# A change to a kernel

A Trainium2 kernel in Tile for eight cores. Each change is traced through the code before it is run; then its result is given, and at the end why.

## The inputs

From the reference program:

~~~python
D_MODEL = 2048
BATCH = 1
SEQ = 1024
DEPTH = 1
CTX_LEN = 256
GRID_W = 64
D_MIX = D_MODEL
D_RWKV = D_MIX // 2
D_POOL = D_MIX - D_RWKV
HEAD_DIM = 64
N_HEADS = D_RWKV // HEAD_DIM
N_DIR = 2
LORA_W = 64
LORA_A = 64
POOL_WINDOWS = (2, 4, 8, 16)
N_POOL_GROUPS = len(POOL_WINDOWS)
POOL_GROUP = D_POOL // N_POOL_GROUPS
N_SHIFT = 3 * D_RWKV + N_DIR * (LORA_W + LORA_A)
O_G_RWKV = N_SHIFT
O_POOL = O_G_RWKV + D_RWKV
O_G_POOL = O_POOL + D_POOL
D_IN = O_G_POOL + D_POOL
RMS_EPS = 1e-6
LNX_EPS = 64e-5
kernel_name = "hybrid_rwkv7_pool_parallel_heads"
_first_inputs = setup_float32
_narrow_inputs = setup_float32
~~~

The reference program's inputs, by name, type and shape, before any split over the cores:

~~~text
x: bfloat16 [1, 1024, 2048]
c: bfloat16 [1, 2048]
ctx: bfloat16 [1, 256, 2048]
c_ctx: bfloat16 [2048]
norm_g: bfloat16 [1, 2048]
w_ada: bfloat16 [1, 2048, 6144]
b_ada: bfloat16 [1, 6144]
w_in: bfloat16 [1, 2048, 6400]
shift_mu: bfloat16 [1, 2, 3328]
w0: bfloat16 [1, 2, 1024]
w_up: bfloat16 [1, 2, 64, 1024]
a0: bfloat16 [1, 2, 1024]
a_up: bfloat16 [1, 2, 64, 1024]
k_k: bfloat16 [1, 1024]
k_a: bfloat16 [1, 1024]
r_k: bfloat16 [1, 16, 64]
lnx_g: bfloat16 [1, 1024]
lnx_b: bfloat16 [1, 1024]
w_pool: bfloat16 [1, 4, 256, 256]
pool_scale: bfloat16 [1, 1024]
w_out: bfloat16 [1, 2048, 2048]
final_g: bfloat16 [2048]
~~~

## The kernel

This version passes the check below. Parts that the changes do not touch are left out, as marked.

~~~python
import numpy as np
import ml_dtypes
from concourse import bass, mybir
BF = mybir.dt.bfloat16
F32 = mybir.dt.float32
ACTF = mybir.ActivationFunctionType
ALU = mybir.AluOpType
NB = ml_dtypes.bfloat16
KAP = float(np.exp(-0.5))
GROUPS = [list(range(8))]
O_LORA = 3072
O_G = 3328
# ... lines 13 to 31 left out
def _consts():
    eye = np.eye(128, dtype=np.float32)
# ... lines 34 to 41 left out
    for d in (0, 1):
        st = up_s if d == 0 else up_s.T
        inc = up_i if d == 0 else up_i.T
# ... lines 45 to 49 left out
    cst = np.concatenate([eye, i64, bd, cm, mask, ones2], 1)
    pools = []
    for w in (2, 4, 8, 16):
# ... lines 53 to 57 left out
        m -= np.eye(64)
        pools.append(np.kron(np.eye(2), m))
    return cst.astype(NB), np.stack(pools).astype(NB).reshape(4 * 128, 128)
C_EYE, C_I64, C_BD, C_CM, C_MASK, C_ON2, C_END = 0, 128, 192, 320, 448, 832, 834
def kernel(tc, ins, outs):
# ... lines 63 to 67 left out
    pid = nc.partition_id()
    from contextlib import ExitStack
    es = ExitStack()
    with es:
        big = es.enter_context(tc.sbuf_pool(name="big", bufs=1))
# ... lines 73 to 84 stand in the diff
                    inst.ins, dep.ins.name, mybir.DependencyInfo(mybir.DependencyClass.Sync, mybir.DependencyReason.DATA), reason="order"
                )
        KB = 1024
        XT = [big.tile([128, 8, 8, 160], BF, name=f"XT{i}", offset=20 * KB * i) for i in range(2)]
        WOFF = {6: 40, 7: 44, 1: 48, 2: 52, 0: 56, 3: 60, 4: 64, 5: 68}
        W = {b: big.tile([128, 16, 128], BF, name=f"W{b}", offset=o * KB) for b, o in WOFF.items() if o < 56}
        def wtile(b):
            W[b] = big.tile([128, 16, 128], BF, name=f"W{b}", offset=WOFF[b] * KB)
        WADA = big.tile([128, 16, 2, 256], BF, name="WADA", offset=72 * KB)
        Z_SCP, Z_DW, Z_PT, Z_AR, Z_WT, Z_RAW = 72 * KB, 87 * KB, 92 * KB, 98 * KB + 512, 118 * KB + 512, 128 * KB + 512
        xo = big.tile([128, 2048], BF, name="xo", offset=Z_AR)
        xc = big.tile([128, 2048], BF, name="xc", offset=Z_AR + 4 * KB)
        xn = big.tile([128, 2048], BF, name="xn", offset=Z_AR + 8 * KB)
        XO = [big.tile([128, 8, 160], BF, name=f"XO{i}", offset=Z_AR + 12 * KB + 2560 * i) for i in range(2)]
        junk = big.tile([128, 2048], BF, name="junk", offset=Z_WT)
        LG = big.tile([128, 8, 2, 160], BF, name="LG", offset=Z_WT + 4 * KB)
        nc.sync.dma_start(out=xo[:], in_=ins["x"][0, :, :])
        nc.sync.dma_start(out=xc[0:32, :], in_=ins["ctx"][0, :, :])
        cst = sb.tile([128, C_END], BF, name="cst")
        nc.scalar.dma_start(out=cst[:], in_=cst_d[:, :])
        eye = cst[:, C_EYE : C_EYE + 128]
        i64 = cst[:, C_I64 : C_I64 + 64]
        bdones = cst[:, C_BD : C_BD + 128]
# ... lines 108 to 131 left out
        bada = sb.tile([2, 3, 256], BF, name="bada")
        nc.scalar.dma_start(
            out=bada[:],
            in_=ins["b_ada"][:, :].rearrange("o (j c) -> o j c", j=3)[:, :, bass.ds(pid * 256, 256)].to_broadcast([2, 3, 256]),
        )
        VT = {}
        def vtrans(vr, n, nm):
            vps = psum([128, 64], "pj", BF)
            nc.tensor.transpose(vps[:, 0:n], vr[0:n, :], eye[0:n, 0:n])
            V = sb.tile([128, 64], F32, name="V" + nm)
            nc.vector.tensor_copy(V[:, 0:n], vps[:, 0:n])
            VT[nm] = V
        def col(name, j=0, n=1):
            nm, b = row[name]
            return VT[nm][:, b + j : b + j + n]
        def wada(j, dst):
            return nc.sync.dma_start(
                out=dst, in_=ins["w_ada"][0, :, bass.ds(pid * 256 + 2048 * j, 256)].rearrange("(k p) c -> p k c", p=128)
            )
        def wload(blk, eng=None):
            off = {1: 1024, 2: 2048, 0: 0, 3: O_G, 4: O_GP}
            if blk >= 6:
                sl = slice(O_LORA + 128 * (blk - 6), O_LORA + 128 * (blk - 5))
            else:
                sl = bass.ds(pid * 128 + off[blk], 128)
            return (eng or nc.sync).dma_start(out=W[blk][:], in_=ins["w_in"][0, :, sl].rearrange("(k p) c -> p k c", p=128))
# ... lines 158 to 164 stand in the diff
        for src, P in ((xo, 128), (xc, 32)):
            ss = tp.tile([128, 1], F32, name="ss", tag="ss")
            nc.scalar.activation(junk[0:P, :], src[0:P, :], ACTF.Square, accum_out=ss[0:P, :])
            nc.vector.tensor_scalar(out=ss[0:P, :], in0=ss[0:P, :], scalar1=1.0 / 2048, scalar2=1e-6, op0=ALU.mult, op1=ALU.add)
            rs = tp.tile([128, 1], F32, name="rs", tag="rs")
            nc.gpsimd.tensor_tensor(out=rs[0:P, :], in0=ss[0:P, :], in1=ph[0:P, 0:1], op=ALU.pow)
            rss.append(rs)
        vr2, n2 = vecs(
            [
                (
                    "mu",
                    ins["shift_mu"][0, :, 0:3072].rearrange("m (j c) -> m j c", j=3)[:, :, bass.ds(pid * 128, 128)],
# ... lines 177 to 192 left out
        xot = []
        for (src, P, dst0), rs in zip(((xo, 128, 0), (xc, 32, 128)), rss):
            nc.vector.tensor_scalar(out=xn[0:P, :], in0=src[0:P, :], scalar1=rs[0:P, :], scalar2=None, op0=ALU.mult)
            for g in range(4):
# ... lines 197 to 200 left out
                eng = nc.vector.tensor_copy if g % 2 == 0 else nc.scalar.copy
# ... lines 202 to 204 left out
        for i, nm in enumerate(("c", "cc")):
# ... lines 206 to 208 left out
            nc.vector.tensor_scalar(out=sg[:], in0=sg[:], scalar1=0.5, scalar2=0.5, op0=ALU.mult, op1=ALU.add)
            nc.vector.tensor_tensor(out=cs[:, :, i], in0=sg[:], in1=cv, op=ALU.mult)
        mo = sb.tile([2, 512], F32, name="mo")
        mps = psum([2, 512], "pj")
        for k in range(16):
            nc.tensor.matmul(mps[:], lhsT=cs[:, k, :], rhs=WADA[:, k, :, :].rearrange("p j c -> p (j c)"), start=(k == 0), stop=(k == 15))
        nc.vector.tensor_tensor(out=mo[:], in0=mps[:], in1=bada[:, 0:2, :].rearrange("p j c -> p (j c)"), op=ALU.add)
        MA = big.tile([2, 8, 512], F32, name="MA", offset=56 * KB)
        with tc.collective(replica_groups=GROUPS, shared_outs=[XT[0][:], MA[:], XT[1][:]], sems=3) as cc:
            i0 = cc.remote_dma_broadcast_einops(XT[0][:], XO[0][:], remote_sem=cc.sems[0], repeat="R p k t -> S p R k t")
            i1 = cc.remote_dma_broadcast_einops(MA[:], mo[:], remote_sem=cc.sems[1], repeat="R p f -> S p R f")
            i2 = cc.remote_dma_broadcast_einops(XT[1][:], XO[1][:], remote_sem=cc.sems[2], repeat="R p k t -> S p R k t")
            cc.wait_inc(cc.sems[0], i0, acquire=[XT[0][:]])
            cc.wait_inc(cc.sems[1], i1, acquire=[MA[:]])
            cc.wait_inc(cc.sems[2], i2, acquire=[XT[1][:]])
        MSC = sb.tile([128, 16, 2], F32, name="MSC")
        MSH = sb.tile([128, 16, 2], F32, name="MSH")
        eye2 = sb.tile([2, 2], F32, name="eye2")
        nc.vector.tensor_copy(eye2[:], eye[0:2, 0:2])
        ngx = sb.tile([128, 8, 4], F32, name="ngx")
        for i in range(2):
            nc.vector.tensor_copy(
                ngx[:].rearrange("p r (b i) -> p r b i", i=2)[:, :, :, i], col("ng", 0, 16).rearrange("p (r b) -> p r b", b=2)
            )
        mtp = psum([128, 8, 2, 2, 2], "pj")
        for r in range(8):
# ... lines 235 to 241 stand in the diff
            scalar=1.0,
            in1=ngx[:],
            op0=ALU.add,
            op1=ALU.mult,
        )
        def modulate(dst, src, k, ctx):
            nc.vector.tensor_scalar(
                out=dst, in0=src, scalar1=MSC[:, k, ctx : ctx + 1], scalar2=MSH[:, k, ctx : ctx + 1], op0=ALU.mult, op1=ALU.add
            )
# ... lines 251 to 265 stand in the diff
        nc.gpsimd.dma_start(out=pm[:], in_=pm_d[bass.ds((pid // 2) * 128, 128), :])
        wup = sb.tile([128, 128], BF, name="wup")
        aup = sb.tile([128, 128], BF, name="aup")
        nc.gpsimd.dma_start(out=wup[:], in_=ins["w_up"][0, :, :, :].rearrange("d r c -> (d r) c"))
        nc.gpsimd.dma_start(out=aup[:], in_=ins["a_up"][0, :, :, :].rearrange("d r c -> (d r) c"))
        vtrans(vr2, n2, "2")
        D = sb.tile([128, 40], F32, name="D")
# ... lines 273 to 278 left out
        def ts(o, i, s1, s2):
            nc.vector.tensor_scalar(out=o, in0=i, scalar1=s1, scalar2=s2, op0=ALU.mult, op1=ALU.add)
# ... lines 281 to 286 left out
        DG = sb.tile([128, 5, 3, 128], BF, name="DG")
        for bi, (nm, j) in enumerate((("r", 0), ("k", 0), ("v", 0), ("l", 0), ("l", 1))):
            m0, m1 = (col("mul", j), col("mul", 2 + j)) if nm == "l" else (col("mu", "rkv".index(nm)), col("mu", 3 + "rkv".index(nm)))
            t = dnew(f"mt{bi}")
            nc.vector.tensor_tensor(out=t, in0=m0, in1=m1, op=ALU.add)
# ... lines 292 to 300 left out
        RAW = {}
        def raw(nm, off):
            t = big.tile([128, 1284], BF, name="raw_" + nm, offset=off)
            for c0 in (0, 257, 258, 1283):
                nc.gpsimd.memset(t[:, c0 : c0 + 1], 0.0)
            RAW[nm] = t
            return t
        def rhs_lat(k, g):
            return XT[k // 8][:, 4 * g : 4 * g + 4, k % 8, 0:128]
        def pmm(p, blk, g, k, tok=None):
            rhs = XT[k // 8][:, :, k % 8, 128:160] if g < 0 else rhs_lat(k, g)
            nc.tensor.matmul(p[:], lhsT=W[blk][:, k, :], rhs=rhs, start=(k == 0), stop=(k == 15))
        def proj(blk, g):
            p = psum([128, 256 if g < 0 else 512], "pj")
            for k in range(16):
                pmm(p, blk, g, k)
            return p
        def raw_out(t, g, p):
            if g < 0:
                nc.scalar.copy(t[:, 1:257], p[:])
            else:
                nc.scalar.copy(t[:, 259 + 512 * g : 259 + 512 * g + 512], p[:])
        SPAN = {-1: (1, 256, 0), 0: (259, 512, 256), 1: (771, 512, 768)}
        def shift(t, bi, g):
            o, nn, _ = SPAN[g]
            p = psum([128, nn], "pj")
# ... lines 327 to 373 stand in the diff
                for c2 in range(2):
                    nc.tensor.transpose(tps[:, c2, :], WPR[:, k, c2 * 128 : (c2 + 1) * 128], eye)
                nc.any.tensor_copy(WPT[:, :, k * 128 : (k + 1) * 128], tps[:])
            for kg in range(4):
                wps = psum([128, 4, 128], "pj")
                for j in range(4):
                    k = kg * 4 + j
                    for c2 in range(2):
                        nc.tensor.matmul(
# ... lines 383 to 395 stand in the diff
        nc.gpsimd.memset(smask[:], 1.0)
        for cix in range(8):
            nc.gpsimd.memset(smask[:, cix * 65 : cix * 65 + 1], 0.0)
        PT = {}
        for nm, dt, z in (("cum", F32, 0), ("sgp", F32, 2080), ("ep", BF, 4160), ("em", BF, 5216)):
            PT[nm] = big.tile([128, 520], dt, name=nm, offset=Z_PT + z)
        def prep(g):
            _, nn, t0 = SPAN[g]
            nch = nn // 64
            c0 = t0 // 64
            def t2(nm, dt=BF, w=None):
                return tp.tile([128, 512 if w is None else w], dt, name=nm, tag=nm, bufs=1)
            ks = t2("ks")
            p = shift(RAW["k"], 1, g)
            nc.scalar.copy(ks[:, 0:nn], p[:])
            p = shift(RAW["v"], 2, g)
            nc.scalar.copy(vs[:, t0 : t0 + nn], p[:])
            if g >= 0:
                rs_ = t2("rs_")
                p = shift(RAW["r"], 0, g)
                nc.scalar.copy(rs_[:, 0:nn], p[:])
            vbp = psum([128, nch, 64], "pj")
            for cix in range(nch):
                cols = slice(t0 + cix * 64, t0 + cix * 64 + 64)
                for h in range(2):
# ... lines 421 to 427 stand in the diff
            nc.vector.tensor_scalar(out=kn[:, 0:nn], in0=ks[:, 0:nn], scalar1=dc("nkk"), scalar2=None, op0=ALU.mult)
            ntk = nn // 128
            np_ = psum([128, 8], "pj")
            for j in range(ntk):
                nc.tensor.matmul(np_[:, 2 * j : 2 * j + 2], lhsT=sq[:, 128 * j : 128 * j + 128], rhs=ones2, start=True, stop=True)
            nf = tp.tile([128, 8], F32, name="nf", tag="nf")
            nc.vector.tensor_scalar(out=nf[:, 0 : 2 * ntk], in0=np_[:, 0 : 2 * ntk], scalar1=1e-24, scalar2=None, op0=ALU.max)
            nr = tp.tile([128, 8], F32, name="nr", tag="nr")
            nc.gpsimd.tensor_tensor(out=nr[:, 0 : 2 * ntk], in0=nf[:, 0 : 2 * ntk], in1=ph[:, 0 : 2 * ntk], op=ALU.pow)
            nrb = tp.tile([128, 8, 64], BF, name="nrb", tag="nrb")
            nc.vector.tensor_copy(nrb[:, 0 : 2 * ntk, :], nr[:, 0 : 2 * ntk].unsqueeze(2).to_broadcast([128, 2 * ntk, 64]))
            rp = psum([128, nn], "pj")
            for j in range(ntk):
                nc.tensor.matmul(
                    rp[:, 128 * j : 128 * j + 128],
                    lhsT=nrb[:, 2 * j : 2 * j + 2, :].rearrange("p a b -> p (a b)"),
                    rhs=eye,
# ... lines 445 to 448 left out
            nc.vector.tensor_tensor(out=kkn[:, 0:nn], in0=rp[:], in1=kn[:, 0:nn], op=ALU.mult)
            kds = []
            for d in range(2):
                zp = psum([128, nn], "pj")
                nc.tensor.matmul(zp[:], lhsT=wup[64 * d : 64 * d + 64, :], rhs=DWT[64 * d : 64 * d + 64, t0 : t0 + nn], start=True, stop=True)
# ... lines 454 to 503 left out
                nc.vector.tensor_scalar(out=na[:, 0:nn], in0=ta[:, 0:nn], scalar1=-0.5, scalar2=-0.5, op0=ALU.mult, op1=ALU.add)
                u = t2("u")
                nc.vector.tensor_scalar(out=u[:, 0:nn], in0=ta[:, 0:nn], scalar1=dc("kah"), scalar2=dc("ka1"), op0=ALU.mult, op1=ALU.add)
                kd = t2(f"kd{d}")
                nc.vector.tensor_tensor(out=kd[:, 0:nn], in0=ks[:, 0:nn], in1=u[:, 0:nn], op=ALU.mult)
                kds.append(kd)
                b_ = t2("b_")
                nc.vector.tensor_tensor(out=b_[:, 0:nn], in0=kkn[:, 0:nn], in1=na[:, 0:nn], op=ALU.mult)
                def v3(t):
                    return t[:, 0:nn].rearrange("p (c e) -> p c e", e=64)
                cs_ = slice(c0, c0 + nch)
                nc.vector.tensor_tensor(out=AR[d][:, cs_, 1, :], in0=v3(kkn), in1=epv[:, :, eo : eo + 64], op=ALU.mult)
                nc.vector.tensor_tensor(out=BK[d][:, cs_, 0, :], in0=v3(b_), in1=emv[:, :, io : io + 64], op=ALU.mult)
                nc.vector.tensor_tensor(out=BK[d][:, cs_, 1, :], in0=v3(kd), in1=emv[:, :, io : io + 64], op=ALU.mult)
                if g >= 0:
                    nc.vector.tensor_tensor(out=AR[d][:, cs_, 0, :], in0=v3(rs_), in1=epv[:, :, io : io + 64], op=ALU.mult)
            if g >= 0:
                kt = t2("kt")
                nc.vector.tensor_tensor(out=kt[:, 0:nn], in0=kds[0][:, 0:nn], in1=kds[1][:, 0:nn], op=ALU.add)
                nc.vector.tensor_tensor(out=rkd[:, t0 - 256 : t0 - 256 + nn], in0=kt[:, 0:nn], in1=rs_[:, 0:nn], op=ALU.mult)
        MIXR = sb.tile([128, 8, 128], BF, name="MIXR")
        MIXP = sb.tile([128, 8, 128], BF, name="MIXP")
        gto = sb.tile([2, 256], F32, name="gto")
        def chunk(i, d):
            return i if d == 0 else (3 - i if i < 4 else 23 - i)
        def vtok(i0):
# ... lines 530 to 556 stand in the diff
                nc.sync.dma_start(out=WO[kk_][:], in_=ins["w_out"][0, kk_ * 128 : kk_ * 128 + 128, :])
        def a2a(src, dst):
            with tc.collective(replica_groups=GROUPS, shared_outs=[dst[:]], sems=1) as cc:
                inc = cc.remote_dma_broadcast_einops(dst[:], src[:], remote_sem=cc.sems[0], rearrange="R p S c -> S p R c")
                cc.wait_inc(cc.sems[0], inc, acquire=[dst[:]])
        mm = nc.tensor.matmul
        m3 = mask.rearrange("p (a b) -> p a b", b=64)
        def unit(i0):
            t4 = tp.tile([128, 2, 2, 4, 64], BF, name="t4", tag="t4", bufs=3)
            par = (i0 // 2) % 2
            for q in range(2):
                i = i0 + q
                for h in range(2):
                    hs = slice(64 * h, 64 * h + 64)
                    p = psum([128, 7, 64], "sc")
                    for d in range(2):
                        c = chunk(i, d)
                        o = p[64 * d : 64 * d + 64]
                        A_, B_, K_ = AR[d][hs, c, 1, :], BK[d][hs, c, 0, :], BK[d][hs, c, 1, :]
                        I_ = i64[hs, :]
# ... lines 577 to 580 left out
                        mm(o[:, 5:7, :], lhsT=A_, rhs=BK[d][hs, c, :, :], start=True, stop=True)
                        mm(o[:, 2, :], lhsT=A_, rhs=I_, start=True, stop=True)
                    nc.vector.tensor_tensor(out=t4[:, h, q, :, :], in0=p[:, 3:7, :], in1=m3[:, 2:6, :], op=ALU.mult)
                    nc.scalar.copy(SCP[:, i, h, :, :], p[:, 0:3, :])
                yield
            def stage(nblk, emit, dst=None):
                res = []
                for r in range(2):
                    p = psum([128, 2, nblk, 64], "nm%d" % r)
# ... lines 590 to 596 stand in the diff
                return res
            def at(res, r, j, q):
                return res[j][64 * r : 64 * r + 64, q]
            def t4v(r, j, q):
                return t4[64 * r : 64 * r + 64, j, q]
# ... lines 602 to 610 left out
            cur = stage(3, e1)
            yield
            def e2(r, j, q, o, cur=cur):
                t = at(cur, r, j, q)
# ... lines 615 to 619 left out
            cur = stage(3, e2)
            yield
# ... lines 622 to 627 left out
            cur = stage(2, e3)
# ... lines 629 to 634 left out
            cur = stage(1, e4)
# ... lines 636 to 642 left out
            cur = stage(4, e5)
# ... lines 644 to 651 left out
            cur = stage(3, e6)
            yield
            for d in range(2):
                p = psum([128, 2, 2, 64], "nm%d" % d)
                for h in range(2):
                    for q in range(2):
                        o = p[64 * h : 64 * h + 64, q]
                        t = at(cur, d, h, q)
                        mm(o[:, 0, :], lhsT=t[:, 2, :], rhs=t[:, 0, :], start=True, stop=True)
                        mm(o[:, 1, :], lhsT=t[:, 1, :], rhs=t[:, 0, :], start=True, stop=True)
                eng = nc.scalar.copy if d == 0 else nc.vector.tensor_copy
                eng(WT[d][:, i0 : i0 + 2, :, :], p[:])
            yield
        YSr = []
        def yscore():
            YS = big.tile([128, 16, 2, 2, 64], BF, name="YS", offset=Z_DW)
            YSr.append(YS)
            for c0 in (8, 12, 4, 16):
                for h in range(2):
                    hs = slice(64 * h, 64 * h + 64)
                    p = psum([128, 4, 2, 64], "sc")
                    for j in range(4):
                        for d in range(2):
                            o = p[64 * d : 64 * d + 64, j]
                            R_ = AR[d][hs, c0 + j, 0, :]
                            mm(o[:, 0, :], lhsT=BK[d][hs, c0 + j, 0, :], rhs=R_, start=True, stop=True)
                            mm(o[:, 1, :], lhsT=BK[d][hs, c0 + j, 1, :], rhs=R_, start=True, stop=True)
                    nc.vector.tensor_tensor(
                        out=YS[:, c0 - 4 : c0, h, :, :],
                        in0=p[:],
                        in1=m3[:, 0:2, :].unsqueeze(1).to_broadcast([128, 4, 2, 64]),
# ... lines 683 to 714 stand in the diff
            def lat(t):
                return t.rearrange("p (q n) -> p q n", q=4)[:, sel, :]
            def q2(t):
                return t.rearrange("p (q n) -> p q n", q=2)
            YS = YSr[0]
            yp = psum([128, 8, 64], "sc")
            for j, c in enumerate(chs):
# ... lines 722 to 732 stand in the diff
            nc.vector.tensor_copy(yb[:], y2)
            sq = tp.tile([128, 512], BF, name="ysq", tag="kd0", bufs=1)
            nc.scalar.activation(sq[:], y2, ACTF.Square)
            np_ = psum([128, 8], "sc")
            for j in range(4):
                mm(np_[:, 2 * j : 2 * j + 2], lhsT=sq[:, 128 * j : 128 * j + 128], rhs=ON2V[:], start=True, stop=True)
            nf = tp.tile([128, 8], F32, name="nf", tag="nf")
            nc.vector.tensor_scalar(out=nf[:], in0=np_[:], scalar1=64e-5, scalar2=None, op0=ALU.add)
            nr = tp.tile([128, 8], F32, name="nr", tag="nr")
            nc.gpsimd.tensor_tensor(out=nr[:], in0=nf[:], in1=ph[:, 0:8], op=ALU.pow)
            yield
            bp = psum([128, 512], "sc")
            mm(bp[:], lhsT=BONW[:], rhs=lat(rkd[:]), start=True, stop=True)
            bo = tp.tile([128, 512], BF, name="bo", tag="u", bufs=1)
            nc.vector.tensor_tensor(out=q2(bo[:]), in0=q2(bp[:]), in1=lat(vs[:, 256:1280]), op=ALU.mult)
            nrb = tp.tile([128, 8, 64], BF, name="nrb", tag="nrb")
            nc.vector.tensor_copy(nrb[:], nr[:].unsqueeze(2).to_broadcast([128, 8, 64]))
            rp = psum([128, 512], "sc")
            for j in range(4):
                mm(rp[:, 128 * j : 128 * j + 128], lhsT=nrb[:, 2 * j : 2 * j + 2, :].rearrange("p a b -> p (a b)"), rhs=eye, start=True, stop=True)
            yn = tp.tile([128, 512], BF, name="yn", tag="kd1", bufs=1)
            nc.vector.tensor_tensor(out=yn[:], in0=rp[:], in1=yb[:], op=ALU.mult)
            yield
            yg = tp.tile([128, 512], BF, name="yg", tag="kkn", bufs=1)
            nc.vector.tensor_scalar(out=yg[:], in0=yn[:], scalar1=col("lnx_g"), scalar2=col("lnx_b"), op0=ALU.mult, op1=ALU.add)
            ys = tp.tile([128, 512], BF, name="ys", tag="b_", bufs=1)
            nc.vector.tensor_tensor(out=ys[:], in0=yg[:], in1=bo[:], op=ALU.add)
            nc.vector.tensor_tensor(
                out=lat(MIXR[:].rearrange("p s t -> p (s t)")),
                in0=q2(ys[:]),
                in1=lat(rowz[:]),
                op=ALU.mult,
            )
            yield
# ... lines 767 to 773 stand in the diff
                            yield
                    th = tp.tile([128, 512], BF, name="gth", tag="gth", bufs=1)
                    nc.scalar.activation(th[:], p[:], ACTF.Tanh, scale=0.5)
# ... lines 777 to 790 stand in the diff
                    out=MIXP[:, 4 * g : 4 * g + 4, :],
                    in0=q[:].rearrange("p (a b) -> p a b", b=128),
                    scalar=col("pool_scale"),
                    in1=gpsil[:, 512 * g : 512 * g + 512].rearrange("p (a b) -> p a b", b=128),
                    op0=ALU.mult,
                    op1=ALU.mult,
                )
                yield
            WADG = big.tile([128, 16, 256], BF, name="WADG", offset=60 * KB)
            wada(2, WADG[:])
            load_wo(range(0, 10))
# ... lines 802 to 848 stand in the diff
            cc.wait_inc(cc.sems[0], inc, acquire=[GTR[:]])
        for _ in post(slice(0, 4, 3), [4, 5, 6, 7, 16, 17, 18, 19]):
            pass
        MX[0] = big.tile([128, 8, 128], BF, name="MX0", offset=Z_WT)
        a2a(MIXR, MX[0])
        GA = big.tile([128, 8, 2048], BF, name="GA", offset=72 * KB)
        fgb = big.tile([128, 2048], BF, name="fgb", offset=Z_WT + 2 * KB)
        nc.scalar.dma_start(out=fgb[:], in_=ins["final_g"][:].unsqueeze(0).to_broadcast([128, 2048]))
        xo2 = big.tile([128, 2048], BF, name="xo2", offset=Z_WT + 6 * KB)
        nc.sync.dma_start(out=xo2[:], in_=ins["x"][0, :, :])
        gtb = big.tile([128, 2048], BF, name="gtb", offset=44 * KB)
        on1 = sb.tile([1, 128], F32, name="on1")
        nc.vector.memset(on1[:], 1.0)
        for kg in range(4):
            p = psum([128, 512], "sc")
            mm(p[:], lhsT=on1[:], rhs=GTR[0:1, 2 * kg : 2 * kg + 2, :], start=True, stop=True)
            nc.scalar.copy(gtb[:, 512 * kg : 512 * kg + 512], p[:])
        yf = big.tile([128, 2048], F32, name="yf", offset=104 * KB)
        for q in range(4):
            p = psum([128, 512], "nm%d" % (q % 2))
            i = 0
            for a in (1, 0):
                for r in range(8):
                    mm(p[:], lhsT=MX[a][:, r, :], rhs=WO[a * 8 + r][:, 512 * q : 512 * q + 512], start=(i == 0), stop=(i == 15))
# ... lines 873 to 883 left out
        with tc.collective(replica_groups=GROUPS, shared_outs=[GA[:]], sems=1) as cc:
            (recv,) = cc.sems
            inc = cc.remote_dma_broadcast_einops(GA[:], yo[:], remote_sem=recv, repeat="R p f -> S p R f")
            cc.wait_inc(recv, inc, acquire=[GA[:]])
        for r in range(8):
            (nc.sync if r % 2 == 0 else nc.scalar).dma_start(out=out[0, r * 128 : (r + 1) * 128, :], in_=GA[:, r, :])
~~~

## The check

Each version is built for the chip and then run in the instruction-level simulator with its race detector on. The run must end, and the outputs must be finite and agree with the reference within bounds. A version can fail by a data race, a semaphore race, a deadlock, NaN or inf, wrong values, a read of memory that it has not written, or a refusal by the build. The simulator fills memory that was never written with NaN and refuses most reads of bytes that still belong to an earlier tile. Tile gives a tile its slot at its first write; tiles of one tag take their slots in the order in which the code first writes them, while other ready work may be reordered; a deadlock over slots is found when the kernel is built.

## Change 1, to the kernel above

~~~diff
--- before.py
+++ after.py
@@ -73,12 +73,12 @@
         sb = es.enter_context(tc.sbuf_pool(name="sb", bufs=1))
         tp = es.enter_context(tc.sbuf_pool(name="tp", bufs=2))
         ps = es.enter_context(tc.psum_pool(name="ps", bufs=2))
-        rot = ["sc", "nm0", "nm1"]
+        rot = ["sc", "nm0", "nm1", "fl", "sc", "nm0", "nm1"]
         def psum(shape, tag, dt=F32):
             if tag == "pj":
                 rot.append(rot.pop(0))
                 tag = rot[-1]
-            return ps.tile(shape, dt, name="ps_" + tag, tag=tag, bufs=2)
+            return ps.tile(shape, dt, name="ps_" + tag, tag=tag, bufs=1 if tag == "fl" else 2)
         def after(inst, *deps):
             for dep in deps:
                 tc.add_manual_dep(
@@ -158,7 +158,6 @@
         wada(1, WADA[:, :, 1, :])
         wada(0, WADA[:, :, 0, :])
         wload(1)
-        wload(2)
         ph = sb.tile([128, 16], F32, name="ph")
         nc.vector.memset(ph[:], -0.5)
         rss = []
@@ -235,7 +234,7 @@
             for j in range(2):
                 for b in range(2):
                     nc.tensor.transpose(mtp[:, r, j, b, :], MA[:, r, j * 256 + b * 128 : j * 256 + b * 128 + 128], eye2[:])
-        nc.vector.tensor_copy(MSH[:].rearrange("p (r b) i -> p r b i", b=2), mtp[:, :, 0, :, :])
+        msh = nc.vector.tensor_copy(MSH[:].rearrange("p (r b) i -> p r b i", b=2), mtp[:, :, 0, :, :])
         nc.vector.scalar_tensor_tensor(
             out=MSC[:].rearrange("p (r b) i -> p r (b i)", b=2),
             in0=mtp[:, :, 1, :, :].rearrange("p r b i -> p r (b i)"),
@@ -251,15 +250,20 @@
         for k in range(16):
             for i, (a, b) in enumerate(((0, 128), (128, 160))):
                 v = XT[k // 8][:, :, k % 8, a:b]
-                modulate(v, v, k, i)
+                if k % 4 == 1:
+                    nc.scalar.activation(v, v, ACTF.Identity, scale=MSC[:, k, i : i + 1], bias=MSH[:, k, i : i + 1])
+                elif k % 4 == 3:
+                    nc.gpsimd.tensor_scalar(
+                        out=v, in0=v, scalar1=MSC[:, k, i : i + 1], scalar2=MSH[:, k, i : i + 1], op0=ALU.mult, op1=ALU.add
+                    )
+                else:
+                    modulate(v, v, k, i)
         for b in (0, 3, 4, 5):
             wtile(b)
-        w6 = wload(6)
-        after(w6, *xot)
+        after(wload(2), msh)
+        wload(6)
         wload(7)
         wload(0)
-        wload(3)
-        wload(4)
         wpl = sb.tile([128, 2, 128], BF, name="wpl")
         nc.gpsimd.dma_start(out=wpl[:], in_=ins["w_pool"][0, 0, :, :].rearrange("(k p) c -> p k c", p=128))
         pm = sb.tile([128, 128], BF, name="pm")
@@ -327,47 +331,13 @@
             for q, dlt in enumerate((0, -1, 1)):
                 nc.tensor.matmul(p[:], lhsT=DG[:, bi, q, :], rhs=t[:, o + dlt : o + dlt + nn], start=(q == 0), stop=(q == 2))
             return p
-        for n_, nm in enumerate("rkv"):
-            raw(nm, Z_RAW + 2592 * n_)
-        for n_ in range(2):
-            raw(f"l{n_}", Z_PT + 2592 * n_)
-        firsts = [(1, -1), (2, -1), (1, 0), (2, 0)]
-        fps = [psum([128, 256 if g < 0 else 512], "pj") for _, g in firsts]
-        for k in range(16):
-            for (blk, g), p in zip(firsts, fps):
-                pmm(p, blk, g, k)
-        for (blk, g), p in zip(firsts, fps):
-            raw_out(RAW["rkv"[blk]], g, p)
-        LO = sb.tile([128, 2, 160], BF, name="LO")
-        lps = psum([128, 2, 160], "pj")
-        for j in range(2):
-            for k in range(16):
-                nc.tensor.matmul(
-                    lps[:, j, :], lhsT=W[6 + j][:, k, :], rhs=XT[k // 8][:, bass.ds(pid, 1), k % 8, :], start=(k == 0), stop=(k == 15)
-                )
-        nc.vector.tensor_copy(LO[:], lps[:])
-        with tc.collective(replica_groups=GROUPS, shared_outs=[LG[:]], sems=1) as cc:
-            inc = cc.remote_dma_broadcast_einops(LG[:], LO[:], remote_sem=cc.sems[0], repeat="R p j t -> S p R j t")
-            cc.wait_inc(cc.sems[0], inc, acquire=[LG[:]])
-        for blk, g in ((0, 0), (1, 1), (2, 1), (0, 1)):
-            raw_out(RAW["rkv"[blk]], g, proj(blk, g))
-        for j in range(2):
-            t = RAW[f"l{j}"]
-            nc.gpsimd.tensor_copy(t[:, 1:257].rearrange("p (r t) -> p r t", r=8), LG[:, :, j, 128:160])
-            (nc.scalar.copy if j else nc.vector.tensor_copy)(t[:, 259:1283].rearrange("p (r t) -> p r t", r=8), LG[:, :, j, 0:128])
-        DWT = big.tile([128, 1280], BF, name="DWT", offset=Z_DW)
-        DAT = big.tile([128, 1280], BF, name="DAT", offset=Z_DW + 2560)
-        for g in (-1, 0, 1):
-            _, nn, t0 = SPAN[g]
-            p = shift(RAW["l0"], 3, g)
-            nc.scalar.activation(DWT[:, t0 : t0 + nn], p[:], ACTF.Tanh)
-            p = shift(RAW["l1"], 4, g)
-            nc.scalar.copy(DAT[:, t0 : t0 + nn], p[:])
         def pool_fold():
             WPR = big.tile([128, 16, 256], BF, name="WPR", offset=72 * KB)
             nc.sync.dma_start(
                 out=WPR[:], in_=ins["w_in"][0, :, bass.ds((pid // 2) * 256 + O_P, 256)].rearrange("(k p) c -> p k c", p=128)
             )
+            wload(3)
+            wload(4)
             WPT = big.tile([128, 2, 2048], BF, name="WPT", offset=Z_WT)
             for k in range(16):
                 tps = psum([128, 2, 128], "pj", BF)
@@ -383,13 +353,54 @@
                             wps[:, j, :], lhsT=WPT[:, c2, k * 128 : (k + 1) * 128], rhs=wpl[:, c2, :], start=(c2 == 0), stop=(c2 == 1)
                         )
                 nc.any.tensor_copy(W[5][:, kg * 4 : kg * 4 + 4, :], wps[:])
+        for n_, nm in enumerate("rkv"):
+            raw(nm, Z_RAW + 2592 * n_)
+        for n_ in range(2):
+            raw(f"l{n_}", Z_PT + 2592 * n_)
+        firsts = [(1, -1), (1, 0), (1, 1)]
+        fps = [psum([128, 256 if g < 0 else 512], "pj") for _, g in firsts]
+        for k in range(16):
+            for (blk, g), p in zip(firsts, fps):
+                pmm(p, blk, g, k)
+        for (blk, g), p in zip(firsts, fps):
+            raw_out(RAW["rkv"[blk]], g, p)
+        raw_out(RAW["v"], -1, proj(2, -1))
+        LO = sb.tile([128, 2, 160], BF, name="LO")
+        lps = psum([128, 2, 160], "pj")
+        for j in range(2):
+            for k in range(16):
+                nc.tensor.matmul(
+                    lps[:, j, :], lhsT=W[6 + j][:, k, :], rhs=XT[k // 8][:, bass.ds(pid, 1), k % 8, :], start=(k == 0), stop=(k == 15)
+                )
+        nc.vector.tensor_copy(LO[:], lps[:])
+        with tc.collective(replica_groups=GROUPS, shared_outs=[LG[:]], sems=1) as cc:
+            inc = cc.remote_dma_broadcast_einops(LG[:], LO[:], remote_sem=cc.sems[0], repeat="R p j t -> S p R j t")
+            cc.wait_inc(cc.sems[0], inc, acquire=[LG[:]])
+        for blk, g in ((2, 0), (0, 0)):
+            raw_out(RAW["rkv"[blk]], g, proj(blk, g))
+        pool_fold()
+        for j in range(2):
+            t = RAW[f"l{j}"]
+            nc.gpsimd.tensor_copy(t[:, 1:257].rearrange("p (r t) -> p r t", r=8), LG[:, :, j, 128:160])
+            (nc.scalar.copy if j else nc.vector.tensor_copy)(t[:, 259:1283].rearrange("p (r t) -> p r t", r=8), LG[:, :, j, 0:128])
+        DWT = big.tile([128, 1280], BF, name="DWT", offset=Z_DW)
+        DAT = big.tile([128, 1280], BF, name="DAT", offset=Z_DW + 2560)
+        for g in (-1, 0, 1):
+            _, nn, t0 = SPAN[g]
+            p = shift(RAW["l0"], 3, g)
+            nc.scalar.activation(DWT[:, t0 : t0 + nn], p[:], ACTF.Tanh)
+            p = shift(RAW["l1"], 4, g)
+            nc.scalar.copy(DAT[:, t0 : t0 + nn], p[:])
         AR = [big.tile([128, 20, 2, 64], BF, name=f"AR{d}", offset=Z_AR + 5 * d * KB) for d in range(2)]
         BK = [big.tile([128, 20, 2, 64], BF, name=f"BK{d}", offset=Z_AR + (10 + 5 * d) * KB) for d in range(2)]
         for d in range(2):
             nc.gpsimd.memset(AR[d][:, 0:4, 0, :], 0.0)
         DEC = sb.tile([128, 20, 2], F32, name="DEC")
-        VB = sb.tile([128, 20, 64], BF, name="VB")
-        VA = sb.tile([128, 20, 128], BF, name="VA")
+        MD = sb.tile([128, 20, 2, 2], F32, name="MD")
+        VB = sb.tile([128, 20, 2, 64], BF, name="VB")
+        nc.gpsimd.memset(VB[:], 0.0)
+        VA = sb.tile([128, 16, 2, 2, 64], BF, name="VA")
+        nc.gpsimd.memset(VA[:], 0.0)
         vs = sb.tile([128, 1280], BF, name="vs")
         rkd = sb.tile([128, 1024], BF, name="rkd")
         smask = sb.tile([128, 520], BF, name="smask")
@@ -421,7 +432,8 @@
                     nc.tensor.matmul(
                         vbp[64 * h : 64 * h + 64, cix, :], lhsT=vs[:, cols], rhs=cmat[:, 64 * h : 64 * h + 64], start=True, stop=True
                     )
-            nc.scalar.copy(VB[:, c0 : c0 + nch, :], vbp[:])
+            nc.scalar.copy(VB[0:64, c0 : c0 + nch, 0, :], vbp[0:64])
+            nc.vector.tensor_copy(VB[64:128, c0 : c0 + nch, 1, :], vbp[64:128])
             sq = t2("b_")
             nc.scalar.activation(sq[:, 0:nn], ks[:, 0:nn], ACTF.Square, scale=col("k_k"))
             kn = t2("kt")
@@ -530,27 +542,21 @@
             p = psum([128, 4, 128], "pj")
             for j in range(4):
                 for d in range(2):
-                    t0 = (i0 + j) * 64
+                    t0 = chunk(i0 + j, d) * 64
                     nc.tensor.matmul(p[64 * d : 64 * d + 64, j, :], lhsT=vs[:, t0 : t0 + 64], rhs=cmat, start=True, stop=True)
-            nc.scalar.copy(VA[:, i0 : i0 + 4, :], p[:])
-        prep(-1)
-        vtok(0)
-        prep(0)
-        pool_fold()
-        prep(1)
-        for i0 in range(4, 20, 4):
-            vtok(i0)
+            for d in range(2):
+                ds_ = slice(64 * d, 64 * d + 64)
+                (nc.vector.tensor_copy if d else nc.scalar.copy)(VA[ds_, i0 % 16 : i0 % 16 + 4, :, d, :], p[ds_].rearrange("p i (h v) -> p i h v", h=2))
         SCP = big.tile([128, 20, 2, 3, 64], BF, name="SCP", offset=Z_SCP)
         WT = [big.tile([128, 20, 2, 64], BF, name=f"WT{d}", offset=Z_WT + 5 * d * KB) for d in range(2)]
-        S_ = big.tile([128, 20, 2, 64], BF, name="S_", offset=53 * KB)
         SBD = big.tile([128, 16, 2, 2, 64], BF, name="SBD", offset=40 * KB)
-        UB = big.tile([128, 20, 2, 64], BF, name="UB", offset=48 * KB)
-        MX = [None, big.tile([128, 8, 128], BF, name="MX1", offset=58 * KB)]
-        nc.gpsimd.memset(S_[:, 0, :, :], 0.0)
-        nc.gpsimd.memset(SBD[:], 0.0)
+        UB = big.tile([128, 16, 2, 2, 64], BF, name="UB", offset=48 * KB)
+        MX = [None, big.tile([128, 8, 128], BF, name="MX1", offset=96 * KB)]
+        nc.gpsimd.memset(SBD[:, 0], 0.0)
+        nc.gpsimd.memset(UB[:], 0.0)
         WO = {}
         def load_wo(rng):
-            woffs = [4 * i for i in range(10)] + [60, 64, 68, 128.5, 132.5, 136.5]
+            woffs = [4 * i for i in range(10)] + [60, 64, 68, 56, 128.5, 132.5]
             for n in rng:
                 kk_ = (n + 8) % 16
                 WO[kk_] = big.tile([128, 2048], BF, name=f"WO{kk_}", offset=int(woffs[n] * KB))
@@ -590,7 +596,7 @@
                     for j in range(2):
                         for q in range(2):
                             emit(r, j, q, p[64 * j : 64 * j + 64, q])
-                    t = tp.tile([128, 2, 4, 64], BF, name="nl%d" % r, tag="nl%d" % r, bufs=5)
+                    t = tp.tile([128, 2, 4, 64], BF, name="nl%d" % r, tag="nl%d" % r, bufs=4)
                     eng = nc.scalar.copy if r == 0 else nc.vector.tensor_copy
                     eng(t[:, :, 0:nblk, :], p[:])
                     res.append(t)
@@ -683,32 +689,32 @@
                         op=ALU.mult,
                     )
                     yield
+        def f2(t):
+            return t.rearrange("p a b -> p (a b)")
         def step(i):
-            st = ps.tile([128, 2, 512], F32, name="ps_st", tag="st", bufs=1)
-            for h in range(2):
-                hs = slice(64 * h, 64 * h + 64)
-                for d in range(2):
-                    o = st[64 * d : 64 * d + 64, h, 0:64]
-                    mm(o, lhsT=WT[d][hs, i, 1, :], rhs=VB[hs, chunk(i, d), :], start=True, stop=False)
-                    mm(o, lhsT=WT[d][hs, i, 0, :], rhs=S_[hs, i, d, :], start=False, stop=True)
-            nc.scalar.copy(UB[0:64, chunk(i, 0), :, :], st[0:64, :, 0:64])
-            nc.vector.tensor_copy(UB[64:128, chunk(i, 1), :, :], st[64:128, :, 0:64])
-            if i >= 4:
-                for h in range(2):
-                    hs = slice(64 * h, 64 * h + 64)
-                    nc.gpsimd.tensor_copy(SBD[hs, i - 4, :, h, :], S_[hs, i, :, :])
+            st = ps.tile([128, 2, 128], F32, name="ps_st", tag="st", bufs=1)
+            for d in range(2):
+                o = st[64 * d : 64 * d + 64, 0, :]
+                mm(o, lhsT=WT[d][:, i, 1, :], rhs=f2(VB[:, chunk(i, d)]), start=True, stop=False)
+                mm(o, lhsT=WT[d][:, i, 0, :], rhs=f2(SBD[:, i % 16, d]), start=False, stop=True)
+            for d in range(2):
+                ds_ = slice(64 * d, 64 * d + 64)
+                eng = nc.vector.tensor_copy if d else nc.scalar.copy
+                eng(UB[ds_, i % 16, :, d, :], st[ds_, 0, :].rearrange("p (h v) -> p h v", h=2))
             yield
             if i == 19:
                 return
-            for d in range(2):
-                ds_ = slice(64 * d, 64 * d + 64)
-                mm(st[:, d, 64:128], lhsT=eye, rhs=S_[:, i, d, :], start=True, stop=False)
-                for h in range(2):
-                    o = st[64 * h : 64 * h + 64, d, 64:128]
-                    mm(o, lhsT=SCP[ds_, i, h, 0, :], rhs=VA[ds_, chunk(i, d), 64 * h : 64 * h + 64], start=False, stop=False)
-                    mm(o, lhsT=SCP[ds_, i, h, 1, :], rhs=UB[ds_, chunk(i, d), h, :], start=False, stop=True)
+            for h in range(2):
+                mm(st[:, 1, :], lhsT=eye, rhs=SBD[:, i % 16, :, h, :], start=(h == 0), stop=False)
+            for h in range(2):
+                mm(st[64 * h : 64 * h + 64, 1, :], lhsT=SCP[:, i, h, 0, :], rhs=f2(VA[:, i % 16, h]), start=False, stop=False)
+            for h in range(2):
+                mm(st[64 * h : 64 * h + 64, 1, :], lhsT=SCP[:, i, h, 1, :], rhs=f2(UB[:, i % 16, h]), start=False, stop=True)
             nc.vector.tensor_tensor(
-                out=S_[:, i + 1, :, :], in0=st[:, :, 64:128], in1=DEC[:, i, :].unsqueeze(2).to_broadcast([128, 2, 64]), op=ALU.mult
+                out=SBD[:, (i + 1) % 16],
+                in0=st[:, 1, :].rearrange("p (d v) -> p d v", d=2).unsqueeze(2).to_broadcast([128, 2, 2, 64]),
+                in1=MD[:, i].unsqueeze(3).to_broadcast([128, 2, 2, 64]),
+                op=ALU.mult,
             )
             yield
         def post(sel, chs):
@@ -722,11 +728,12 @@
                 sl = (c, 23 - c)
                 for d in range(2):
                     i = sl[d]
-                    mm(yp[:, j, :], lhsT=SBD[:, i - 4, d, :, :].rearrange("p a b -> p (a b)"), rhs=AR[d][:, c, 0, :], start=(d == 0), stop=False)
+                    mm(yp[:, j, :], lhsT=SBD[:, i % 16, d, :, :].rearrange("p a b -> p (a b)"), rhs=AR[d][:, c, 0, :], start=(d == 0), stop=False)
                 for h in range(2):
                     o = yp[64 * h : 64 * h + 64, j, :]
-                    mm(o, lhsT=VA[:, c, 64 * h : 64 * h + 64], rhs=YS[:, c - 4, h, 1, :], start=False, stop=False)
-                    mm(o, lhsT=UB[:, c, h, :], rhs=YS[:, c - 4, h, 0, :], start=False, stop=True)
+                    for d in range(2):
+                        mm(o, lhsT=VA[:, sl[d] % 16, h, d, :], rhs=YS[:, c - 4, h, 1, :], start=False, stop=False)
+                        mm(o, lhsT=UB[:, sl[d] % 16, h, d, :], rhs=YS[:, c - 4, h, 0, :], start=False, stop=(d == 1))
             yield
             y2 = yp[:].rearrange("p a b -> p (a b)")
             yb = tp.tile([128, 512], BF, name="yb", tag="ks", bufs=1)
@@ -767,7 +774,7 @@
         def filler():
             for g in range(2):
                 for blk, dst in ((3, rowz), (4, gpsil)):
-                    p = psum([128, 512], "sc")
+                    p = psum([128, 512], "fl")
                     for k in range(16):
                         pmm(p, blk, g, k)
                         if k % 4 == 3:
@@ -777,14 +784,15 @@
                     sg_ = tp.tile([128, 512], BF, name="gs", tag="gs", bufs=1)
                     nc.vector.tensor_scalar(out=sg_[:], in0=th[:], scalar1=0.5, scalar2=0.5, op0=ALU.mult, op1=ALU.add)
                     nc.vector.tensor_tensor(out=dst[:, 512 * g : 512 * g + 512], in0=p[:], in1=sg_[:], op=ALU.mult)
-                p = psum([128, 4, 128], "sc")
+                p = psum([128, 4, 128], "fl")
                 for j in range(4):
                     for k in range(16):
                         mm(p[:, j, :], lhsT=XT[k // 8][:, 4 * g + j, k % 8, 0:128], rhs=W[5][:, k, :], start=(k == 0), stop=(k == 15))
-                    yield
+                        if k % 8 == 7:
+                            yield
                 yt = tp.tile([128, 4, 128], BF, name="yt", tag="gth", bufs=1)
                 nc.scalar.copy(yt[:], p[:])
-                q = psum([128, 512], "sc")
+                q = psum([128, 512], "fl")
                 for j in range(4):
                     mm(q[:, 128 * j : 128 * j + 128], lhsT=yt[:, j, :], rhs=pm[:], start=True, stop=True)
                 nc.vector.scalar_tensor_tensor(
@@ -802,47 +810,60 @@
             a2a(MIXP, MX[1])
             for _ in range(4):
                 yield
-            gps = psum([2, 256], "sc")
+            gps = psum([2, 256], "fl")
             for k in range(16):
                 mm(gps[:], lhsT=cs[:, k, :], rhs=WADG[:, k, :], start=(k == 0), stop=(k == 15))
             nc.vector.tensor_tensor(out=gto[:], in0=gps[:], in1=bada[:, 2, :], op=ALU.add)
             load_wo(range(10, 16))
             yield
-        pend = [unit(i0) for i0 in range(0, 20, 2)]
-        started = 0
-        act = []
-        si = 0
-        curstep = None
-        extra = [yscore()]
-        fill = [filler()]
         ready = set()
-        while pend or act or si < 20 or curstep or extra or fill:
-            if pend and (len(act) == 0 or (len(act) < 3 and act[-1][2] >= 3)):
-                act.append([pend.pop(0), 2 * started, 0])
-                started += 1
-            for u in list(act):
-                try:
-                    next(u[0])
-                    u[2] += 1
-                except StopIteration:
-                    act.remove(u)
-                    ready.update((u[1], u[1] + 1))
-            if curstep is None and si < 20 and si in ready:
-                if si == 16:
-                    extra.append(post(slice(1, 3), list(range(8, 16))))
-                curstep = step(si)
-                si += 1
-            if curstep is not None:
-                try:
-                    next(curstep)
-                except StopIteration:
-                    curstep = None
-            for lst in (extra, fill):
-                if lst:
+        st_ = {"i": 0, "cur": None}
+        def drive(pend, last, extra, fill):
+            act = []
+            while pend or act or st_["i"] < last or st_["cur"] or extra or fill:
+                if pend and (len(act) == 0 or (len(act) < 3 and act[-1][2] >= 3)):
+                    i0 = pend.pop(0)
+                    act.append([unit(i0), i0, 0])
+                for u in list(act):
                     try:
-                        next(lst[0])
+                        next(u[0])
+                        u[2] += 1
                     except StopIteration:
-                        lst.pop(0)
+                        act.remove(u)
+                        ready.update((u[1], u[1] + 1))
+                if st_["cur"] is None and st_["i"] < last and st_["i"] in ready:
+                    if st_["i"] == 16:
+                        extra.append(post(slice(1, 3), list(range(8, 16))))
+                    st_["cur"] = step(st_["i"])
+                    st_["i"] += 1
+                if st_["cur"] is not None:
+                    try:
+                        next(st_["cur"])
+                    except StopIteration:
+                        st_["cur"] = None
+                for lst in (extra, fill):
+                    if lst:
+                        try:
+                            next(lst[0])
+                        except StopIteration:
+                            lst.pop(0)
+        def mdec(a, b):
+            for h in range(2):
+                nc.gpsimd.tensor_tensor(
+                    out=MD[:, a:b, :, h], in0=DEC[:, a:b, :], in1=bdones[:, 64 * h : 64 * h + 1].unsqueeze(1).to_broadcast([128, b - a, 2]), op=ALU.mult
+                )
+        prep(-1)
+        vtok(0)
+        mdec(0, 4)
+        raw_out(RAW["v"], 1, proj(2, 1))
+        raw_out(RAW["r"], 1, proj(0, 1))
+        prep(0)
+        drive([0, 2], 4, [], [])
+        prep(1)
+        mdec(4, 20)
+        for i0 in range(4, 20, 4):
+            vtok(i0)
+        drive(list(range(4, 20, 2)), 20, [yscore()], [filler()])
         GTR = big.tile([2, 8, 256], F32, name="GTR", offset=Z_AR + 10 * KB)
         with tc.collective(replica_groups=GROUPS, shared_outs=[GTR[:]], sems=1) as cc:
             inc = cc.remote_dma_broadcast_einops(GTR[:], gto[:], remote_sem=cc.sems[0], repeat="R p f -> S p R f")
~~~

### Trace

1. Hunks in diff order.
 - `rot` gains "fl" (one buffer); `psum` picks `bufs=1 if tag == "fl" else 2`.
 - `wload(2)` leaves the early loads; `msh` names the MSH copy.
 - Modulation of XT splits over ACT (k%4==1), GpSimd (k%4==3) and DVE; `after(w6, *xot)` becomes `after(wload(2), msh)`.
 - `wload(3)`, `wload(4)` move into `pool_fold`, which is now called before the LG reads; projections of v and r for g=1 move behind `prep(-1)`.
 - VB, VA, UB and SBD become block-diagonal, with 16 step slots for the last three; MD is new; S_ goes.
 - MX1 moves to 96 KB, a WO tile to 56 KB; nl gets 4 buffers.
 - `step`, `post` and `filler` are rewritten; the loop becomes `drive`, called twice.

2. PSUM space. Before, `st` was [128,2,512] F32: 4 KiB, two banks. Now [128,2,128] F32 is 1 KiB, one bank. sc 2 + nm0 2 + nm1 2 + fl 1 + st 1 = 8 banks, exactly what the Trainium skill's PSUM page gives. `firsts` holds three tiles at once; any three neighbours in the cyclic `rot` have distinct tags, so the single fl slot cannot be wanted twice there.

3. SBUF space. The WO offset 136.5 is gone, so the printed `big` tiles end at 136.5 KB rather than 140.5: 4096 bytes freed. Growth: VB 2560 to 5120 (+2560), VA 5120 to 8192 (+3072), MD +320, nl two tags times 1024 less (-2048). Net +3904, less than 4096. Space closes on the printed lines.

4. Modulation. ACT computes func(scale*in+bias) with [128,1] F32 pointers; GpSimd operands are all SBUF (XT, MSC, MSH). In place with identical patterns. Legal. `wload(2)` fills W2 at 52..56 KB, allocated early and untouched by MA (56..72 KB).

5. Does `pool_fold()` trample LG? WPT is 2*2048*2 = 8 KiB at Z_WT..Z_WT+8 KB; LG is 5120 bytes at Z_WT+4 KB. They overlap, and the code writes WPT before `nc.gpsimd.tensor_copy(... LG[:, :, j, 128:160])`. Slots come at first write, and LG's release depends on all its accessors, the later reads included. So WPT's first copy waits for the LG reads. Do those need anything from `pool_fold`? They need the collective (LO, from `lps`) and the RAW l tiles, memset earlier. Up to seven `tps` tiles may fill PSUM meanwhile, yet the LG copies need no PSUM. No cycle; those ready copies may be reordered ahead.

6. The same question for UB. UB is 16*2*2*64*2 = 8 KiB at 48..56 KB, over W1 and W2. `nc.gpsimd.memset(UB[:], 0.0)` stands before `raw_out(RAW["v"], 1, proj(2, 1))`, which still reads W2. The memset must wait for that projection. The projection needs XT, W2 and a PSUM slot freed by `prep(-1)` or `vtok(0)`; none reads UB. UB is first needed by step 0, later in code. GpSimd's `pow` in `prep(-1)` stands behind the memset in code, but is other ready work and may pass it. Acyclic, though it rests on that reordering.

7. RAW coverage. `prep(-1)` reads columns 0..257 of k and v: the memsets of 0 and 257 and the g=-1 writes cover them. `prep(0)` with dlt=+1 reads up to column 771, the first of g=1; k g=1 is in `firsts`, v and r g=1 are written just before `prep(0)`. W0 at 56..60 KB is still intact, since its WO successor is loaded in `filler`.

8. `step`, first trip i=0. SBD[:,0] is zeroed, VB[:, chunk(0,d)] comes from `prep(-1)` with off-diagonals zeroed. For d, lhsT [128,64], rhs [128,128], output st[64d..64d+63, 0, :], distinct quadrants, so the two starts do not clear each other. UB[ds_, 0, :, d, :] takes the diagonal; the rest is the memset zero. Then the eye matmuls add both h slices of SBD (one zero per partition), giving the old S_. Its start clears bits of the whole bank, including row 0, but that group is finished and only bits are cleared. The half-partition matmuls accumulate on set bits. Row 0 readers and row 1 writes share a bank; Tile serializes same-bank pairs of engines within a tensor.

9. The decay product: out [128,2,2,64], in0 broadcast over h, in1 MD[:, i] broadcast over v; one PSUM input only. MD = DEC times column 64h of `bdones`; that constant's body is left out, its name and block use fit ones on the diagonal. `mdec(0,4)` follows `prep(-1)`, `mdec(4,20)` follows `prep(1)`. The DEC writes themselves are left out.

10. Middle and last trips. Step 15 writes SBD[0]; steps 16..19 reuse slots 0..3, and step 19 returns before writing. `vtok(16)` rewrites VA slots 0..3 after the first `drive` finished steps 0..3. vtok for d=1, i=4 needs chunk 19, ready after `prep(1)`. In `post`, c=4 uses i=4 and i=19 (slot 3); c=16 uses slot 0 and i=7. VA at slot i, d holds chunk(i,d)=c in both cases. The sums match the former full-K matmul.

11. `drive`. First call: units 0 and 2, steps 0..3; ends when i=4 and `cur` is None. Second call: units 4..18, each step taking three rounds, so step 16 starts no earlier than about round 36. `post` reads rowz from g=1, which `filler` writes on about its 22nd resume (4+4+8+1+4 yields first). Written before read. rows of YS come from `yscore`, eight yields, ahead of `post` in `extra`.

12. nl with four buffers. A new unit starts after three resumes of the last; if each stage ends in one yield, two units are in stages at once, two tiles per tag a round. A tile read one round later is free before the fourth successor. Even a reader two rounds later reads it in the matmul before the copy that reuses the slot. Some stage bodies are left out, so a longer life is not settled.

13. The fl slot in `filler`: each `p` is read by DVE or ACT before the next fl tile is written; `yt` is copied before `q`. No pj user runs inside the second `drive`. Closed.

14. MX1 at 96..98 KB overlaps ep and em, but its first write is the `a2a` after all three preps; YS ends at 95 KB. GA at 72..104 KB covers MX1, last read before `yo` is formed; the slot waits for it. WO at 56..60 KB follows W0 and misses WADG (60..68).

15. Weighing: the riskiest new accesses are UB's memset over W2 and WPT's write over LG, each ahead of the last read in code. Both are closed by release depending on all accessors, with no path back from reader to writer. The remaining doubt is a slot deadlock there or in the nl tag. Values and indices agree throughout. The forecast is a pass.

Verdict before the run: it passes the check (chance of passing: 75 in 100).

### Result

The version passed the check.

## Why change 1 passed

A near version read memory that it had not written, or went out of bounds:

~~~text
concourse.bass_interp.WorkerFailure: Worker process crashed during simulation: 1 (exit code 1), 2 (exit code 1), 3 (exit code 1), 4 (exit code 1), 5 (exit code 1), 6 (exit code 1), 7 (exit code 1), 8 (exit code 1)
Worker 1 raised RuntimeError: Attempt to read data for sbuf tensor raw_r_389 (id: 54) accessed memory that's partially uninitialized
(The other workers' errors are in this exception's `raised`, and on stderr.)
~~~

From that version to this one:

~~~diff
--- before.py
+++ after.py
@@ -857,6 +857,6 @@
         mdec(0, 4)
         raw_out(RAW["v"], 1, proj(2, 1))
+        raw_out(RAW["r"], 1, proj(0, 1))
         prep(0)
-        raw_out(RAW["r"], 1, proj(0, 1))
         drive([0, 2], 4, [], [])
         prep(1)
~~~

The near version broke in the g=0 slice of the token shift, at its right edge. `shift` reads `t[:, o + dlt : o + dlt + nn]` for `dlt` in 0, -1, 1, and `SPAN[0]` is `(259, 512, 256)`. `prep(0)` therefore reads columns 260 to 771 at `dlt` 1, while `raw_out` for g=0 writes only 259 to 770. Column 771 is the first one that `raw_out` for g=1 writes, and the memsets cover only 0, 257, 258 and 1283.

The change takes the g=1 projections of r and v out of the early loop and writes them later. k is safe through `firsts`, v through `raw_out(RAW["v"], 1, proj(2, 1))`, and r through `raw_out(RAW["r"], 1, proj(0, 1))`. All three stand before `prep(0)`.

The near version differs only in having the r line after `prep(0)`. `shift(RAW["r"], 0, g)` then came before any write of column 771, and the simulator stopped on `raw_r_389` as "partially uninitialized". That the column was 771 is worked out from the code; the message names only the tensor.

The rule comes from the code's slice bounds and the check's ban on reading unwritten memory: a dependency can only follow a write that stands earlier in the code. The pass settles nothing about the chip.

The trace in hindsight. The forecast was right. Step 7 decided it: it recounted the read "up to column 771, the first of g=1" and closed it for k by `firsts` and for v and r by the lines just before `prep(0)`. Step 1 is wrong in one detail: `SBD` does not become block-diagonal with 16 step slots. Its tile line `[128, 16, 2, 2, 64]` is unchanged, and the old `step` already wrote `SBD[hs, i - 4, :, h, :]` over zeros; the change makes it hold the state itself, indexed modulo 16. The last sentence but one of step 12 holds in code order, for `nl0`, only for `r` 0: `stage` writes the `nl0` copy of `r` 0 before it emits `r` 1, and `at` takes `res[j]` for either `r`, so such a late read of `nl0` for `r` 1 would stand behind the copy, which the release would make wait. Neither point changes the forecast.

Step 15 ranked the UB memset over W2 and WPT over LG as riskiest, whereas the near version broke at the place of step 7. The pass settles that neither overlap, nor the nl tag with four buffers, makes a deadlock in the build.

Step 6 rested on reordering of ready GpSimd work. Step 9 rested on the left-out body of `bdones` and the left-out DEC writes, and step 12 on left-out stage bodies.

To carry over. When a change moves the writing of one slice of a buffer later, check every reader of the neighbouring slice for a halo column, here the `dlt` of 1 in `shift`, and see that the write still stands ahead of that reader.
